# A change to a kernel

A Trainium2 kernel in raw Bass. Each change is traced through the code before it is run; then its result is given, and at the end why.

## The inputs

From the reference program:

~~~python
D_MODEL = 1024
BATCH = 1
SEQ = 128
DEPTH = 2
DEC_BATCH = 1
DEC_SEQ = 128
PAST_LEN = 128
GRID_W = 64
N_EVEN = (DEPTH + 1) // 2
N_ODD = DEPTH // 2
A_W = D_MODEL // 2
DH_A = 64
H_A = A_W // DH_A
NA_KH = 8
NA_KW = 16
QCB = 16
KCB = 32
NCB = GRID_W // QCB
B_W = D_MODEL // 2
DK = 128
DV = 128
H_B = B_W // DK
CONV_K = 3
CHUNK = 64
MIX_W = A_W + B_W
IN_COLS = 3 * A_W + 4 * B_W + 4 * H_B
POOL_WINDOWS = (2, 4, 8, 16)
POOL_G = D_MODEL // len(POOL_WINDOWS)
D_FF = 7 * D_MODEL // 2
N_EXP = 8
TOP_K = 2
EPS = 1e-6
NEG_INF = -1e30
kernel_name = 'hybrid_diffusion_prefix_step'
_drawn_inputs = setup_inputs
def setup_inputs(seed: int = 0) -> dict:
    key = jax.random.key(seed)
    keys = iter(jax.random.split(key, 40))
    def nrm(shape, scale):
        return jax.random.normal(next(keys), shape, jnp.float32) * scale
    d = D_MODEL
    dt = jnp.exp(jax.random.uniform(next(keys), (N_EVEN, 2, H_B), jnp.float32, math.log(1e-3), math.log(1e-1)))
    a_log = jnp.log(jax.random.uniform(next(keys), (N_EVEN, 2, H_B), jnp.float32, 1.0, 16.0))
    return {
        'x_prompt': nrm((BATCH, SEQ, d), 1.0),
        'x_sample': nrm((DEC_BATCH, DEC_SEQ, d), 1.0),
        'cache_k_ctx': nrm((DEC_BATCH, N_EVEN, PAST_LEN, H_A, DH_A), 1.0),
        'cache_v_ctx': nrm((DEC_BATCH, N_EVEN, PAST_LEN, H_A, DH_A), 1.0),
        'state_delta': nrm((DEC_BATCH, N_EVEN, 2, H_B, DK, DV), 0.1),
        'c': nrm((DEC_BATCH, d), 1.0),
        'c_ctx': nrm((d,), 1.0),
        'w_mod': nrm((DEPTH, d, 6 * d), 0.5 * d ** -0.5),
        'b_mod': nrm((DEPTH, 6 * d), 0.02),
        'norm_g': 1.0 + nrm((DEPTH, 2, d), 0.1),
        'final_g': 1.0 + nrm((d,), 0.1),
        'w_in': nrm((N_EVEN, d, IN_COLS), d ** -0.5),
        'conv_w': nrm((N_EVEN, CONV_K, 3 * B_W), CONV_K ** -0.5),
        'a_log': a_log,
        'dt_bias': dt + jnp.log(-jnp.expm1(-dt)),
        'rpb': nrm((N_EVEN, H_A, 2 * NA_KH - 1, 2 * NA_KW - 1), 0.1),
        'o_gain': 1.0 + nrm((N_EVEN, DV), 0.1),
        'w_out': nrm((N_EVEN, MIX_W, d), MIX_W ** -0.5),
        'ffn_gate': nrm((N_EVEN, d, D_FF), d ** -0.5),
        'ffn_up': nrm((N_EVEN, d, D_FF), d ** -0.5),
        'ffn_down': nrm((N_EVEN, D_FF, d), D_FF ** -0.5),
        'pool_w': nrm((N_ODD, len(POOL_WINDOWS), POOL_G, POOL_G), POOL_G ** -0.5),
        'pool_scale': 1.0 + nrm((N_ODD, d), 0.1),
        'w_router': nrm((N_ODD, d, N_EXP), d ** -0.5),
        'moe_gate': nrm((N_ODD, N_EXP, d, D_FF), d ** -0.5),
        'moe_up': nrm((N_ODD, N_EXP, d, D_FF), d ** -0.5),
        'moe_down': nrm((N_ODD, N_EXP, D_FF, d), D_FF ** -0.5),
    }
def setup_inputs(seed=0):
    import zlib
    import numpy as np
    out = dict(_drawn_inputs(seed))
    spreads = {}
    factors = {'rpb': 32.299, 'o_gain': 3.639, 'cache_k_ctx': 3.035}
    for name, (base, spread) in spreads.items():
        noise = np.random.default_rng([zlib.crc32(name.encode()), seed]).standard_normal(out[name].shape)
        drawn = base * np.exp(spread * noise) if base else spread * noise
        out[name] = __import__('jax').numpy.asarray(drawn.astype(out[name].dtype))
    for name, factor in factors.items():
        out[name] = (out[name] * factor).astype(out[name].dtype)
    return out
~~~

## The kernel

This version passes the check below. Parts that the changes do not touch are left out, as marked.

~~~python
from contextlib import ExitStack
import concourse.bass as bass
from concourse import mybir
F32 = mybir.dt.float32
R32 = mybir.dt.float32r
I32 = mybir.dt.int32
U32 = mybir.dt.uint32
BF16 = mybir.dt.bfloat16
ALU = mybir.AluOpType
ACT = mybir.ActivationFunctionType
AX = mybir.AxisListType
P = 128
D = 1024
KT = D // P
NB = 2
H_A, DH_A, A_W = 8, 64, 512
H_B, DK, B_W = 4, 128, 512
GRID_W = 64
# ... lines 19 to 22 left out
NC = D_FF // 512
N_EXP = 8
# ... lines 25 to 29 left out
SPLIT = 3
# ... lines 31 to 38 left out
MOE = FFN + UNITS_E
TOK = 32
POS_G = (3, 2, 4, 2, 3, 3, 3, 2)
POS_RANK = (0, 7, 1, 6, 2, 3, 4, 5)
RANK_CAP = tuple(TOK * POS_G[POS_RANK.index(r)] for r in range(N_EXP))
G_SUM = tuple(sum(POS_G[:i]) for i in range(N_EXP + 1))
REGION = 3 * P
# ... lines 46 to 51 left out
PASS_CHUNKS = 2 * G_SUM[N_EXP]
# ... lines 53 to 58 left out
def part_at(i, phase, g):
    return 4 * G_SUM[i] + PHASES.index(phase) * POS_G[i] + g
def chunk_at(i, c, g):
    return 2 * G_SUM[i] + c * POS_G[i] + g
UNIT_OF = {unit_at(i, ph, u): (i, ph, u) for i in range(N_EXP) for ph in (*PHASES, "D0", "D1")
           for u in range(3 if ph == "D1" else 4)}
PARTS = [(i, ph, g) for i in range(N_EXP) for ph in PHASES for g in range(POS_G[i])]
COUNTED = []
# ... lines 67 to 69 left out
PASS_COUNTED = COUNTED[-1]
STORES = tuple(4 if g == 2 else 8 for g in POS_G)
STORE_SUM = tuple(sum(STORES[:i]) for i in range(N_EXP + 1))
# ... lines 73 to 75 left out
def splits(a, b):
    return [("split", i) for i in range(a, b)]
ORDER = (mods(0) + splits(0, WOUT) + mods(1) + mods(2) + splits(WOUT, WOUT + 2) + mods(3) + mods(4) + splits(WOUT + 2, MOE)
         + mods(5))
AT = {unit: n for n, unit in enumerate(ORDER)}
FFN_N = AT["split", FFN]
MOE_N = len(ORDER)
assert MOE_N % RAW == 0 and UNITS_E % RAW == 0 and FFN % SPLIT == 0 and MOE % SPLIT == 0
# ... lines 84 to 102 stand in the diff
    shape = list(ap.shape)
    shape.insert(axis, n)
    return ap.unsqueeze(axis).broadcast_to(shape)
def build(nc, x_prompt, x_sample, cache_k, cache_v, state0, c, c_ctx, w_mod, b_mod, norm_g, final_g,
          w_in, conv_w, a_log, dt_bias, rpb, o_gain, w_out, ffn_gate, ffn_up, ffn_down, pool_w,
          pool_scale, w_router, moe_gate, moe_up, moe_down,
          y_prompt, y_sample, new_k, new_v, new_state):
    top = ExitStack()
    with top:
# ... lines 112 to 114 left out
        rows_io = nc.dram_tensor("rows_io", (N_EXP * REGION, D), F32, kind="Internal").ap()
        gate_rows = nc.dram_tensor("gate_rows", (4, NB, D), F32, kind="Internal").ap()
        raw_full = [top.enter_context(nc.semaphore(f"raw_full{i}")) for i in range(RAW)]
        ps = top.enter_context(nc.psum_tensor("ps", [P, 8, 512], F32))
# ... lines 119 to 136 left out
        ones = sbuf(top, "ones", [P])
# ... lines 138 to 156 left out
        R = sbuf(mixer, "R", [16, P])
# ... lines 158 to 191 left out
        gate_bc = sbuf(tail, "gate_bc", [2, NB, D])
        tmp = sbuf(tail, "tmp", [NB, 512])
# ... lines 194 to 206 left out
        band = sbuf(tail, "band", [4, P])
# ... lines 208 to 212 left out
        yrow = sbuf(tail, "yrow", [D])
        xrow = sbuf(tail, "xrow", [D])
        finalg = sbuf(tail, "finalg", [D])
        hm = sbuf(tail, "hm", [4, 512])
        iota = sbuf(tail, "iota", [P])
        sup = sbuf(tail, "sup", [P])
        w_rt = sbuf(tail, "w_rt", [KT, 32])
        rt = sbuf(tail, "rt", [16, NB, N_EXP])
# ... lines 221 to 231 left out
        ffT0 = sbuf(tail, "ffT0", [4, 512])
        tail.close()
        ring = (*(flat2(ring_a[:, 2 * k:2 * k + 2].rearrange("p a j n -> p a (j n)")) for k in range(3)),
                ring_b[:, 0],
                *(flat2(raw[:, 2 * k:2 * k + 2].rearrange("p a j n -> p a (j n)")) for k in range(3)),
                ring_b[:, 1])
        ring_full = (s["ring0"], s["ring1"], s["ring2"], s["ring3"], raw_full[0], raw_full[2], raw_full[4], s["ring7"])
        ring_base = (0, 0, 0, 0, *[16 * (MOE_N // RAW)] * 3, 0)
        sgm = gate_bc[:, 0].rearrange("p b (h n) -> p (b h) n", n=512)
        ffT = (ffT0, xn1.rearrange("p b (h n) -> p (b h) n", n=512))
        counted_base = SPLIT + MOE
        hbase = NB * NC
# ... lines 244 to 250 stand in the diff
        mrow0 = M1[:, 0:4].rearrange("p a n -> p (a n)")
        mrow1 = CTa[:, 12:16].rearrange("p a n -> p (a n)")
        mrows = (mrow0, mrow1, mrow1, mrow0, mrow0, sg[:, 0])
        block = top.enter_context(nc.Block())
        def flat(t):
            return t.rearrange("p a b -> p (a b)")
        def load(sp, s0, slot, src):
            sp.wait_ge(s["lo_ready"], s0 - RAW + 1)
            sp.dma_start(raw[:, slot % RAW], src).then_inc(raw_full[slot % RAW], 16)
        def load_unit(sp, unit, src):
            n = AT[unit]
            if n >= RAW:
                kind, i = ORDER[n - RAW]
                sp.wait_ge(s["lo_ready" if kind == "split" else "mod_used"], i + 1)
# ... lines 265 to 268 left out
        def split_hi(act, i, slot, w, turn):
            act.wait_ge(raw_full[slot % RAW], 16 * turn)
            act.wait_ge(s["weights_used"], i + 1)
            nc.scalar.activation(w_hi[:, w % SPLIT], raw[:, slot % RAW], ACT.Copy).then_inc(s["hi_ready"], 1)
        def split_lo(dve, i, slot, w):
            dve.wait_ge(s["hi_ready"], i + 1)
            nc.vector.tensor_tensor(w_lo[:, w % SPLIT], raw[:, slot % RAW], w_hi[:, w % SPLIT].bitcast(F32),
                                    ALU.subtract).then_inc(s["lo_ready"], 1)
        def unit_hi(act, i):
            n = AT["split", i]
# ... lines 279 to 285 left out
        def multiply(pe, i, k, xh, xl, kt0, banks, start, stop, ready=None, done=False):
            pe.wait_ge(s["lo_ready"], i + 1)
            for b, bank in banks:
                cut = slice(b * P, b * P + P)
# ... lines 290 to 309 left out
            last.then_inc(s["weights_used"], 1)
        @block.sync
        def _(sp):
            for part, src in ((rowsA[0:8, :], c_ctx.rearrange("(k p) -> k p", p=P)),
# ... lines 314 to 318 left out
                sp.dma_start(part, src).then_inc(s["rows_loaded"], 16)
# ... lines 320 to 441 left out
            passes = nc.sync.value_load(npass[0:1, 0:1], min_val=1, max_val=3)
# ... lines 443 to 453 left out
        def _(pool):
            steps = [0]
            def step(ins):
                steps[0] += 1
                ins.then_inc(s["pool_step"], 1)
                pool.wait_ge(s["pool_step"], steps[0])
# ... lines 460 to 473 left out
            for r in range(NROW):
                cut = slice(r * GRID_W, (r + 1) * GRID_W)
# ... lines 476 to 497 left out
            nc.gpsimd.tensor_copy(attn[:, :, :], rep(sm[:, 8], 2, P)).then_inc(s["grep_ready"], 1)
# ... lines 499 to 522 left out
            for d in range(2):
                cut = LT.rearrange("p (b d h) n -> p b d h n", b=NB, d=2)[strips[1 - d], :, d, :, strips[d]]
# ... lines 525 to 529 left out
            pool.wait_ge(s["m1_turned"], 20)
            pool.wait_ge(s["kdf_ready"], 1)
            pool.wait_ge(s["ktok_saved"], 1)
            for d in range(2):
                nc.gpsimd.tensor_tensor(CTa[:, 4 * d:4 * d + 4], b_ch[:, 8:10].rearrange("p a (c n) -> p (a c) n", n=P),
                                        rep(sm[:, 13, 4 * d:4 * d + 4], 2, P), ALU.mult).then_inc(s["kd_ready"], 1)
            def store_gates(n, first, count):
                pool.wait_ge(s["gate_rows_saved"], n)
                cut = slice(2 * (first % 2), 2 * (first % 2) + 2 * count)
                pool.dma_start(gate_rows[first:first + count].rearrange("i b (t p) -> t (i b) p", p=P), grow[0:KT, cut])\
                    .then_inc(s["gate_rows_stored"], 16)
                pool.wait_ge(s["gate_rows_stored"], 16 * n)
            def fetch_gate(i):
                for b in range(NB):
                    pool.dma_start(gate_bc[:, i % 2, b], gate_rows[i, b].partition_broadcast(P))\
                        .then_inc(s["gate_b" if i % 2 else "gate_a"], 16)
            store_gates(1, 0, 2)
            pool.wait_ge(s["qs_turned"], 1)
            fetch_gate(0)
            fetch_gate(1)
            pool.wait_ge(s["y_turned"], 2)
            pool.wait_ge(s["kv_stored"], 32)
            pool.wait_ge(s["state_stored"], 16)
# ... lines 553 to 564 left out
            nc.gpsimd.tensor_tensor(band[:, :, :], band[:, :, :], rep(ident[:, :], 1, 4), ALU.subtract).then_inc(s["band_ready"], 1)
# ... lines 566 to 575 left out
            for r in range(N_EXP):
                last = nc.gpsimd.memset(caps[:, r:r + 1], float(RANK_CAP[r]))
            step(last)
            nc.gpsimd.iota(iota[:, :], pattern=[[1, P]], base=0, channel_multiplier=0,
                           allow_small_or_imprecise_dtypes=True).then_inc(s["band_ready"], 1)
            pool.wait_ge(s["poolw_loaded"], 32)
            pool.wait_ge(s["scp_ready"], 2)
            for b, w in ((1, poolw1), (0, poolw0)):
                nc.gpsimd.tensor_tensor(w[:, :, :], poolw0[:, :, :], rep(scp[:, 2, :, b], 2, POOL_G), ALU.mult)\
                    .then_inc(s["poolw_scaled"], 1)
            store_gates(2, 2, 1)
            pool.wait_ge(s["x_updated"], 2)
            fetch_gate(2)
            pool.wait_ge(s["route_ready"], 1)
            pool.wait_ge(s["rows_cleared"], 16)
            for b in range(NB):
                pool.wait_ge(s["tokens_saved"], b + 1)
                for i in range(2):
                    nc.gpsimd.indirect_dma_start(rows_io[:, :], bass.IndirectOffsetOnAxis(ap=slot[:, i, b:b + 1], axis=0),
                                                 htok[:, b], None).then_inc(s["rows_sent"], 16)
            store_gates(3, 3, 1)
            pool.wait_ge(s["x_updated"], 4)
            fetch_gate(3)
            def fetch_rows(dst, i, b, name):
                nc.gpsimd.indirect_dma_start(dst, None, rows_io[:, :],
                                             bass.IndirectOffsetOnAxis(ap=kept[:, i, b:b + 1], axis=0)).then_inc(s[name], 16)
            pool.wait_ge(s["route_ready"], 2)
# ... lines 603 to 615 stand in the diff
            def step(ins):
                steps[0] += 1
                ins.then_inc(s["act_step"], 1)
                act.wait_ge(s["act_step"], steps[0])
            def fetch(dst, src, name):
                act.dma_start(dst, src).then_inc(s[name], 16)
            act.wait_ge(s["rows_turned"], 1)
            nc.scalar.activation(csil[:, :], ps[:, 7, 0:16], ACT.Silu).then_inc(s["csil_ready"], 1)
            def copy_rows(g, bank):
                act.wait_ge(s["mod_used"], MOD_KT * (g + 1))
                nc.scalar.activation(mrows[g], ps[:, bank, :], ACT.Copy).then_inc(s["mod_rows_copied"], 1)
            def norm(i):
                xn = xn0 if i == 0 else xn1
                for b in range(NB):
                    if i == 0:
                        act.wait_ge(s["x_loaded"], 32)
                    else:
                        act.wait_ge(s["x_updated"], 2 * i - 1 + b)
                    step(nc.scalar.activation(xn[:, b], x[:, b], ACT.Square, accum_out=sumsq[:, b:b + 1]))
                    nc.scalar.activation(std[:, b:b + 1], sumsq[:, b:b + 1], ACT.Sqrt, scale=1.0 / D, bias=eps[:, 0:1])\
                        .then_inc(s["std_ready"], 1)
            def preload(func, i):
                nc.scalar.activation(junk[:, i:i + 1], eps[:, :], func)
            def modulate(m, i, hTf, hTh=None):
                for b in range(NB):
                    act.wait_ge(s["xn_turned"], 2 * m + b + 1)
# ... lines 642 to 645 left out
                    last.then_inc(s["hT_by_scalar"], 1)
                    if hTh is None:
                        continue
                    act.wait_ge(s["hT_by_scalar"], 2 * m + b + 1)
                    act.wait_ge(s["hT_by_vector"], 2 * m + b + 1)
                    nc.scalar.activation(hTh[:, :, b * P:b * P + P], hTf[:, :, b * P:b * P + P], ACT.Copy)\
                        .then_inc(s["h_hi_ready"], 1)
            norm(0)
            copy_rows(0, 0)
            act.wait_ge(s["scp_ready"], 1)
            modulate(0, 0, hTf0, hTh0)
            def copy_proj(i):
                kind, _ = WIN_ORDER[i]
                act.wait_ge(s["weights_used"], used(2 * i + 1))
# ... lines 660 to 668 left out
                nc.scalar.activation(out, src, ACT.Copy, scale=scale).then_inc(s["proj_saved"], 1)
# ... lines 670 to 675 left out
            act.wait_ge(s["soft_in"], 1)
            act.wait_ge(s["small_loaded"], 64)
# ... lines 678 to 680 left out
            nc.scalar.activation(sm[:, 4], sm[:, 3], ACT.Ln, bias=1.0).then_inc(s["softplus_l"], 1)
# ... lines 682 to 687 left out
            act.wait_ge(s["k_turned"], 1)
# ... lines 689 to 791 left out
            def save_gates(n, bank, first, count):
# ... lines 793 to 795 left out
                cut = slice(2 * (first % 2), 2 * (first % 2) + 2 * count)
# ... lines 797 to 804 left out
            for b in range(NB):
                nc.scalar.activation(hTh1[:, :, b * P:b * P + P], ps[:, 2 * b:2 * b + 2, :].rearrange("p a (c n) -> p (a c) n", n=P),
                                     ACT.Copy).then_inc(s["yT_hi"], 1)
# ... lines 808 to 813 left out
            act.wait_ge(s["state_stored"], 16)
# ... lines 815 to 817 left out
            act.dma_start(rows_io.rearrange("(p k) (h n) -> p (k h) n", p=P, n=512), rep(zeros, 1, 2 * REGION * N_EXP // P))\
                .then_inc(s["rows_cleared"], 16)
            def ffn_silu(i_gate):
                act.wait_ge(s["weights_used"], used(i_gate))
                for b in range(NB):
                    nc.scalar.activation(sg[:, b], ps[:, 2 * b, :], ACT.Silu).then_inc(s["silu_ready"], 1)
            def ffn_hidden(c):
                for b in range(NB):
                    act.wait_ge(s["h_turned"], NB * c + b + 1)
                    nc.scalar.activation(hcTh[:, :, b * P:b * P + P], ps[:, 2 * b + 1, :].rearrange("p (t n) -> p t n", n=P),
                                         ACT.Copy).then_inc(s["hc_hi"], 1)
# ... lines 829 to 845 left out
            for b in range(NB):
                act.wait_ge(s["pooled"], 2 * b + 2)
                nc.scalar.activation(hTf1[:, 4:8, b * P:b * P + P], ps[:, 1 - b].rearrange("p (t n) -> p t n", n=P), ACT.Copy)\
                    .then_inc(s["yp_by_scalar"], 1)
# ... lines 850 to 852 left out
            preload(ACT.Exp, 1)
            def save_tokens(b):
                act.wait_ge(s["htok_turned"], b + 1)
                nc.scalar.activation(htok[:, b], ps[:, 4 + 2 * b:6 + 2 * b, :], ACT.Copy).then_inc(s["tokens_saved"], 1)
            save_tokens(0)
            save_tokens(1)
            act.wait_ge(s["mask_ready"], 2)
            nc.scalar.activation(rt[:, 5, :, 1:2], rt[:, 5, :, 0:1], ACT.Exp).then_inc(s["route_exp"], 1)
            preload(ACT.Silu, 2)
            def save_rows(p, i):
                act.wait_ge(s["xg_turned"], N_EXP * p + i + 1)
                q, n = i % 2, TOK * POS_G[i]
                nc.scalar.activation(hTf1[:, :, q * P:q * P + n].rearrange("p (a c) n -> p a c n", c=4),
                                     ps[:, 6:8, :].rearrange("p a (c n) -> p a c n", n=P)[:, :, :, 0:n], ACT.Copy)\
                    .then_inc(s["xg_hi"], 1)
            def save_hidden(p, i, c):
                w = WIDTH[c]
                for g in range(POS_G[i]):
                    at = chunk_at(i, c, g)
                    act.wait_ge(s["h_turned"], hbase + PASS_CHUNKS * p + at + 1)
                    nc.scalar.activation(ffT[c][:, g, 0:w], ps[:, 6 + at % 2, 0:w], ACT.Copy).then_inc(s["hc_hi"], 1)
            def gate_silu(p, i, c):
                w = WIDTH[c]
                act.wait_ge(s["h_ready"], hbase + PASS_CHUNKS * p + chunk_at(i, c, 0))
                for g in range(POS_G[i]):
                    part = part_at(i, f"G{c}", g)
                    act.wait_ge(s["part_done"], PASS_PARTS * p + part + 1)
# ... lines 880 to 887 stand in the diff
                act.wait_ge(s["y_saved"], N_EXP * p + i + 2)
                rows_e = rows_io.rearrange("(e r) n -> e r n", r=REGION)
                for g in range(POS_G[i]):
                    row = TOK * POS_G[i] * p + TOK * g
                    if g == 2 and POS_G[i] == 3:
                        for j in range(4):
                            act.dma_start(rows_e[e, bass.ds(row, TOK), 256 * j:256 * j + 256],
                                          yrow[TOK * j:TOK * j + TOK, 512:768]).then_inc(s["rows_stored"], 16)
                        continue
                    for h in range(2):
                        j = 2 * (g % 2) + h
                        act.dma_start(rows_e[e, bass.ds(row, TOK), 512 * h:512 * h + 512],
                                      yrow[TOK * j:TOK * j + TOK, 512 * (g // 2):512 * (g // 2) + 512])\
# ... lines 901 to 906 stand in the diff
            experts = [0]
            for r in POS_RANK[1:]:
                experts.append(nc.scalar.value_load(order[0:1, r:r + 1], min_val=0, max_val=N_EXP - 1))
            passes = nc.scalar.value_load(npass[0:1, 0:1], min_val=1, max_val=3)
            with act.Fori(0, passes) as p:
                for i in range(N_EXP):
                    if i:
                        save_hidden(p, i - 1, 1)
                    gate_silu(p, i, 0)
                    if i:
                        store_result(p, i - 1, experts[i - 1])
                    save_hidden(p, i, 0)
# ... lines 919 to 934 stand in the diff
            VT = nc.vector.tensor_tensor
            def step(ins):
                steps[0] += 1
                ins.then_inc(s["dve_step"], 1)
                dve.wait_ge(s["dve_step"], steps[0])
            dve.wait_ge(s["rows_turned"], 2)
            dve.wait_ge(s["csil_ready"], 1)
# ... lines 942 to 946 left out
            def save_cols(g, bank):
                dve.wait_ge(s["mod_cols_turned"], g + 1)
                first = (0, 16, 32, 56, 72, None)[g]
                cuts = (((slice(48, 56), slice(0, 2)), (slice(88, 96), slice(2, 4))) if g == 5 else
                        ((slice(first, first + 16), slice(0, 4)),))
                for cut, j in cuts:
                    last = VT(mcol_all[:, cut, :].rearrange("p (j t) b -> p j t b", t=4),
                              ps[:, bank, :].rearrange("p (t j w) -> p j t w", j=4, w=32)[:, j, :, 0:NB],
                              rep(flat(bcol)[:, cut].rearrange("p (j t) -> p j t", t=4), 3, NB), ALU.add)
                last.then_inc(s["mod_cols_saved"], 1)
            def scales(i, saved):
                dve.wait_ge(s["mod_cols_saved"], saved)
                c = 24 * (i % 2) + 8
                step(nc.vector.scalar_tensor_tensor(scp[:, i], mcol[:, i // 2, c:c + 8], 1.0,
                                                    rep(ng_cols[:, i], 2, NB), ALU.add, ALU.mult))
            def inverse_length(i, b):
                dve.wait_ge(s["std_ready"], 2 * i + b + 1)
                step(nc.vector.reciprocal(rstd[:, b:b + 1], std[:, b:b + 1]))
            def norm(i):
                xn = xn0 if i == 0 else xn1
                for b in range(NB):
                    inverse_length(i, b)
                    nc.vector.tensor_scalar(xn[:, b], x[:, b], rstd[:, b:b + 1], None, ALU.mult).then_inc(s["xn_ready"], 1)
            def modulate(m, i, hTf, hTh=None, hTl=None):
                for b in range(NB):
                    dve.wait_ge(s["xn_turned"], 2 * m + b + 1)
# ... lines 973 to 976 left out
                    last.then_inc(s["hT_by_vector"], 1)
                for b in range(NB if hTh is not None else 0):
                    dve.wait_ge(s["h_hi_ready"], 2 * m + b + 1)
                    VT(hTl[:, :, b * P:b * P + P], hTf[:, :, b * P:b * P + P], hTh[:, :, b * P:b * P + P].bitcast(F32),
                       ALU.subtract).then_inc(s["h_lo_ready"], 1)
# ... lines 982 to 984 left out
            dve.sem_inc(s["scp_ready"], 1)
# ... lines 986 to 992 left out
            dve.wait_ge(s["small_loaded"], 64)
            step(VT(col(0).rearrange("p (b n) -> p b n", b=NB), ab[:, :, 0:8], rep(dtb[:, :], 1, NB), ALU.add))
            nc.vector.tensor_scalar(col(2), col(0), 0.0, None, ALU.max)
            nc.vector.scalar_tensor_tensor(col(1), col(0), -1.0, col(0), ALU.mult, ALU.max).then_inc(s["soft_in"], 1)
            dve.wait_ge(s["softplus_l"], 1)
            dve.wait_ge(s["soft_in"], 1)
            nc.vector.tensor_scalar(col(9), col(6), 0.5, 0.5, ALU.mult, ALU.add).then_inc(s["g_ready"], 1)
            step(VT(col(7), col(2), col(4), ALU.add))
            nc.vector.scalar_tensor_tensor(col(8).rearrange("p (b n) -> p b n", b=NB), col(7).rearrange("p (b n) -> p b n", b=NB),
                                           -1.0, rep(sm[:, 5, 0:8], 1, NB), ALU.mult, ALU.mult).then_inc(s["g_ready"], 1)
# ... lines 1003 to 1019 left out
            for b in range(NB):
                dve.wait_ge(s["gcrow_turned"], b + 1)
                for d in range(2):
                    cut = slice(8 * b + 4 * d, 8 * b + 4 * d + 4)
# ... lines 1024 to 1055 left out
            for b in range(NB):
                cut = slice(8 * b, 8 * b + 8)
# ... lines 1058 to 1063 left out
            nc.vector.scalar_tensor_tensor(qv, qv, DK ** -0.5, inv[:, 0:8], ALU.mult, ALU.mult).then_inc(s["qn_ready"], 1)
# ... lines 1065 to 1074 left out
            for b in range(NB):
                dve.wait_ge(s["qk_turned"], b + 1)
                for d in range(2):
                    cut = slice(8 * b + 4 * d, 8 * b + 4 * d + 4)
# ... lines 1079 to 1090 left out
            def update_level(l):
                dve.wait_ge(s["xx_saved"], 4 * l + 4)
                for g in range(4):
                    cut = slice(4 * g, 4 * g + 4)
# ... lines 1095 to 1100 left out
                        nc.vector.tensor_scalar(LT[part, cut, strips[1 - g % 2]], out[part], -1.0, None, ALU.mult).then_inc(s["xx_saved"], 1)
# ... lines 1102 to 1107 left out
            for b in range(NB):
                for d in range(2):
                    cut = slice(8 * b + 4 * d, 8 * b + 4 * d + 4)
# ... lines 1111 to 1139 left out
            nc.vector.tensor_scalar(sm[:, 15, 0:8], sm[:, 14, 0:8], 1.0 / DK, EPS, ALU.mult, ALU.add).then_inc(s["yss_ready"], 1)
# ... lines 1141 to 1155 left out
            def update_half(i, b, h):
                cut = slice(512 * h, 512 * h + 512)
# ... lines 1158 to 1192 left out
            dve.sem_inc(s["scp_ready"], 1)
# ... lines 1194 to 1209 left out
            for b in range(NB):
                inverse_length(2, b)
                nc.vector.tensor_scalar(bandr[:, b], band[:, :, :], rstd[:, b:b + 1], None, ALU.mult).then_inc(s["bandr_ready"], 1)
            for b in range(NB):
                dve.wait_ge(s["pooled"], 2 * b + 1)
                nc.vector.tensor_copy(hTf1[:, 0:4, b * P:b * P + P], ps[:, 2 * b].rearrange("p (t n) -> p t n", n=P))\
                    .then_inc(s["yp_by_vector"], 1)
            dve.wait_ge(s["gate_a"], 64)
            for b in range(NB):
                dve.wait_ge(s["pool_mixed"], b + 1)
                step(update_half(2, b, 0))
                update_half(2, b, 1).then_inc(s["x_updated"], 1)
                dve.wait_ge(s["x_updated"], 4 + b + 1)
# ... lines 1223 to 1225 left out
            dve.wait_ge(s["logits_turned"], 1)
            nc.vector.tensor_copy(lg, ps[:, 0, 0:256]).then_inc(s["logits_saved"], 1)
            dve.wait_ge(s["logits_turned"], 2)
# ... lines 1229 to 1240 left out
            dve.sem_inc(s["mask_ready"], 1)
            VT(rt[:, 5, :, 0:1], rt[:, 1, :, 1:2], rt[:, 1, :, 0:1], ALU.subtract).then_inc(s["mask_ready"], 1)
            dve.wait_ge(s["pos_turned"], 1)
            step(VT(rt[:, 11], ps[:, 1, 0:16].rearrange("p (b e) -> p b e", b=NB), rep(rowbase[:, :], 1, NB), ALU.add))
            def select():
                for b in range(NB):
                    nc.vector.tensor_scalar(sel[:, b], iota[:, :], rt[:, 11, b, 0:1], rt[:, 7, b, 0:1], ALU.is_equal, ALU.mult)\
                        .then_inc(s["sel_ready"], 1)
            select()
            for i in range(2):
                last = VT(rt[:, 8 + i], rt[:, 3 + i], rt[:, 11], ALU.mult)
            step(last)
            step(nc.vector.tensor_reduce(rt[:, 13, 0, 0:4], rt[:, 8:10].rearrange("p i b e -> p (i b) e"), AX.X, ALU.add))
            nc.vector.tensor_copy(slot.rearrange("p i b -> p (i b)"), rt[:, 13, 0, 0:4]).then_inc(s["route_ready"], 1)
            count, key, rank, ranked, by_rank, over = (rk[:, i] for i in range(6))
            step(nc.vector.tensor_copy(count, ps[:, 1, 16:24]))
            step(nc.vector.scalar_tensor_tensor(key, count, float(N_EXP), keybase[:, :], ALU.mult, ALU.add))
            step(VT(pick[:, 0], rep(key, 1, N_EXP), rep(key, 2, N_EXP), ALU.is_gt))
            step(nc.vector.tensor_reduce(rank, pick[:, 0], AX.X, ALU.add))
            step(VT(hot[:, :, :], rep(rank, 1, N_EXP), rep(iota[:, 0:N_EXP], 2, N_EXP), ALU.is_equal))
            VT(pick[:, 0], hot[:, :, :], rep(iota[:, 0:N_EXP], 1, N_EXP), ALU.mult)
            step(VT(pick[:, 1], hot[:, :, :], rep(count, 1, N_EXP), ALU.mult))
            nc.vector.tensor_reduce(ranked, pick[:, 0], AX.X, ALU.add)
            step(nc.vector.tensor_reduce(by_rank, pick[:, 1], AX.X, ALU.add))
            nc.vector.tensor_copy(order[:, :], ranked)
            step(VT(over, by_rank, caps[:, :], ALU.is_gt))
            step(nc.vector.tensor_reduce(rt[:, 12, 0, 0:1], over, AX.X, ALU.max))
            nc.vector.tensor_scalar(npass[:, :], rt[:, 12, 0, 0:1], 2.0, 1.0, ALU.mult, ALU.add).then_inc(s["route_ready"], 1)
            dve.wait_ge(s["route_exp"], 1)
            step(nc.vector.tensor_scalar(rt[:, 5, :, 2:3], rt[:, 5, :, 1:2], 1.0, None, ALU.add))
            step(nc.vector.reciprocal(rt[:, 5, :, 3:4], rt[:, 5, :, 2:3]))
            step(VT(rt[:, 5, :, 4:5], rt[:, 5, :, 3:4], rt[:, 5, :, 1:2], ALU.mult))
# ... lines 1273 to 1278 stand in the diff
            gate_kept = rt[:, 14, 1, 0:4].rearrange("p (i b) -> p i b", i=2)
            gate_late, apart = rt[:, 15, 0, 0:2], rt[:, 15, 0, 2:4]
            moved = rt[:, 15, 1, 0:4].rearrange("p (i b) -> p i b", i=2)
            VT(apart, at[:, 1], at[:, 0], ALU.subtract)
            step(VT(gate_final, final, rt[:, 5, :, 3:5].rearrange("p b i -> p i b"), ALU.mult))
            VT(gate_kept, rt[:, 5, :, 3:5].rearrange("p b i -> p i b"), gate_final, ALU.subtract)
            VT(gate_late, gate_final[:, 0], gate_final[:, 1], ALU.add)
            step(VT(moved, final, rep(apart, 1, 2), ALU.mult))
            VT(at_kept[:, 0], at[:, 0], moved[:, 0], ALU.add)
# ... lines 1288 to 1293 stand in the diff
                for g in range(POS_G[i]):
                    part, at = part_at(i, f"U{c}", g), chunk_at(i, c, g)
                    dve.wait_ge(s["part_done"], PASS_PARTS * p + part + 1)
                    dve.wait_ge(s["silu_ready"], hbase + PASS_CHUNKS * p + at + 1)
                    VT(hm[:, g, 0:w], sgm[:, g, 0:w], ps[:, part % 4, 0:w], ALU.mult).then_inc(s["h_ready"], 1)
            dve.wait_ge(s["route_ready"], 2)
            passes = nc.vector.value_load(npass[0:1, 0:1], min_val=1, max_val=3)
            dve.wait_ge(s["rows_cleared"], 16)
            with dve.Fori(0, passes) as p:
# ... lines 1303 to 1305 left out
                dve.wait_ge(s["xg_turned"], N_EXP * p + 1)
                nc.vector.tensor_scalar(rt[:, 11, :, 0:1], rt[:, 11, :, 0:1], float(TOK * POS_G[0]), None, ALU.subtract)\
                    .then_inc(s["sel_ready"], 1)
                dve.wait_ge(s["sel_ready"], (NB + 1) * p + NB + 1)
                select()
            dve.wait_ge(s["gate_b"], 64)
            dve.wait_ge(s["picked"], 64)
            for b in range(NB):
                acc = picked[b][:, 0]
                step(nc.vector.tensor_scalar(acc, acc, rt[:, 14, 1, b:b + 1], None, ALU.mult))
# ... lines 1316 to 1326 stand in the diff
                nc.vector.scalar_tensor_tensor(xn1[:, b], x[:, b], rstd[:, b:b + 1], finalg[:, :], ALU.mult, ALU.mult)\
                    .then_inc(s["y_ready"], 1)
        @block.tensor
        def _(pe):
            MM = nc.tensor.matmul
            def turn(out, src, n=P):
                return nc.tensor.transpose(out, src, ident[0:n, 0:n])
            pe.sem_inc(s["weights_used"], SPLIT)
            pe.wait_ge(s["consts_ready"], 1)
            pe.wait_ge(s["rows_loaded"], 96)
            turn(ps[:, 7, 0:92], rowsA[0:92, :], 92).then_inc(s["rows_turned"], 1)
            turn(ps[:, 6, 128:224], rowsB[0:96, :], 96).then_inc(s["rows_turned"], 1)
            def mod_product(i, bank):
# ... lines 1340 to 1342 left out
                for j in range(4):
                    last = MM(ps[32 * j:32 * j + 32, bank, :], cstat[:, kt, :], raw[:, n % RAW, j, :],
                              start=kt == 0, stop=kt == MOD_KT - 1)
                last.then_inc(s["mod_used"], 1)
            def turn_cols(g, bank):
                pe.wait_ge(s["mod_rows_copied"], g + 1)
                for t in range(4):
                    last = turn(ps[:, bank, t * P:t * P + P], mrows[g][:, t * P:t * P + P])
                last.then_inc(s["mod_cols_turned"], 1)
            def turn_xn(m, nidx, xn):
                for b in range(NB):
                    pe.wait_ge(s["xn_ready"], 2 * nidx + b + 1)
                    for t in range(KT):
                        last = turn(ps[:, 4 + 2 * b + t // 4, (t % 4) * P:(t % 4 + 1) * P], xn[:, b, t * P:t * P + P])
                    last.then_inc(s["xn_turned"], 1)
# ... lines 1358 to 1364 left out
            pe.wait_ge(s["small_loaded"], 64)
            pe.wait_ge(s["cols_saved"], 1)
            for b in range(NB):
                pe.wait_ge(s["hT_by_scalar"], b + 1)
                pe.wait_ge(s["hT_by_vector"], b + 1)
# ... lines 1370 to 1372 left out
            pe.wait_ge(s["h_lo_ready"], 2)
            pe.wait_ge(s["mod_cols_saved"], 1)
            for i, (kind, _) in enumerate(WIN_ORDER):
                b0 = 4 * (i % 2)
                if i >= 2:
                    pe.wait_ge(s["proj_saved"], i - 1)
                for h in range(2):
# ... lines 1380 to 1383 left out
                    pe.wait_ge(s["lo_ready"], n + 1)
# ... lines 1385 to 1393 left out
                    last.then_inc(s["weights_used"], 1)
            pe.wait_ge(s["proj_saved"], 7)
# ... lines 1396 to 1461 left out
            for b in range(NB):
                for h in range(H_A):
                    at = 4 * (h % 2) + h // 2
                    cut = slice(h * DH_A, h * DH_A + DH_A)
# ... lines 1466 to 1713 left out
            def gather(p):
                pe.wait_ge(s["sel_ready"], (NB + 1) * p + NB)
                pe.wait_ge(s["hc_hi"], hbase + PASS_CHUNKS * p)
                for t in range(KT):
                    for b in range(NB):
                        last = MM(ps[:, 6 + t // 4, (t % 4) * P:(t % 4 + 1) * P], htok[:, b, t * P:t * P + P], sel[:, b],
                                  start=b == 0, stop=b == NB - 1)
                last.then_inc(s["xg_turned"], 1)
# ... lines 1722 to 1730 left out
            def product(p, i, phase, between=None):
                w, q = WIDTH[int(phase[1])], i % 2
                for kt in range(KT):
# ... lines 1734 to 1737 left out
                    for g in range(POS_G[i]):
# ... lines 1739 to 1745 left out
                        if kt == KT - 1:
                            last.then_inc(s["part_done"], 1)
                    if kt % 2 == 1 and kt < KT - 1:
                        last.then_inc(s["weights_used"], 1)
                    if between is not None:
                        between(kt)
            def turn_hidden(p, i, c, g):
                at = chunk_at(i, c, g)
                pe.wait_ge(s["h_ready"], hbase + PASS_CHUNKS * p + at + 1)
                pe.wait_ge(s["hc_hi"], hbase + PASS_CHUNKS * p + at - 1)
                for t in range(WIDTH[c] // P):
                    last = turn(ps[:, 6 + at % 2, t * P:t * P + P], hm[:, g, t * P:t * P + P])
                last.then_inc(s["h_turned"], 1)
# ... lines 1759 to 1763 left out
            def down_product(p, i, c):
                groups, per = POS_G[i], WIDTH[c] // P
                pe.wait_ge(s["hc_hi"], hbase + PASS_CHUNKS * p + chunk_at(i, c, groups - 1) + 1)
                if c == 0:
                    pe.wait_ge(s["y_saved"], N_EXP * p + i + 1)
                for l in range(4 * per):
# ... lines 1770 to 1775 left out
                    for g in range(groups):
                        cut = slice(t * P + TOK * j, t * P + TOK * j + TOK)
# ... lines 1778 to 1782 left out
                        for h in range(2):
                            k = 2 * (g % 2) + h
                            last = MM(ps[TOK * k:TOK * k + TOK, 4 + g // 2, :], ffT[c][:, g, cut],
                                      wt[:, 512 * h:512 * h + 512], start=st, stop=en)
                    if l % 4 == 3:
                        last.then_inc(s["weights_used"], 1)
# ... lines 1789 to 1793 left out
            pe.wait_ge(s["mod_cols_saved"], 6)
            turn_gates(3, 3, 0)
            pe.wait_ge(s["tokens_saved"], 2)
            gather(0)
            pe.wait_ge(s["route_ready"], 2)
            passes = nc.tensor.value_load(npass[0:1, 0:1], min_val=1, max_val=3)
            with pe.Fori(0, passes) as p:
                pe.wait_ge(s["xg_hi"], N_EXP * p + 1)
                for i in range(N_EXP):
                    product(p, i, "G0", turns(p, i - 1, 1) if i else None)
                    if i:
                        down_product(p, i - 1, 1)
                    product(p, i, "U0")
                    product(p, i, "G1", turns(p, i, 0))
                    down_product(p, i, 0)
                    product(p, i, "U1", rows_between(p, i + 1))
                    if i < N_EXP - 1:
# ... lines 1811 to 1818 stand in the diff
_OUTS = [(1, 128, 1024), (1, 128, 1024), (1, 1, 128, 8, 64), (1, 1, 128, 8, 64), (1, 1, 2, 4, 128, 128)]
def kernel(**inputs):
    import numpy as _np
    import concourse.bacc as _bacc
    from concourse import mybir as _mybir
    from concourse.bass_utils import run_bass_kernel_spmd as _run
    nc = _bacc.Bacc("TRN2", target_bir_lowering=False, num_devices=1, dynamic_dma_scratch_size=1024)
# ... lines 1826 to 1835 left out
~~~

## The check

Each version is built for the chip and then run in the instruction-level simulator with its race detector on. The run must end, and the outputs must be finite and agree with the reference within bounds. A version can fail by a data race, a semaphore race, a deadlock, NaN or inf, wrong values, a read of memory that it has not written, or a refusal by the build. The simulator fills memory that was never written with NaN and refuses most reads of bytes that still belong to an earlier tile.

## Change 1, to the kernel above

~~~diff
--- before.py
+++ after.py
@@ -84,19 +84,19 @@
 WIN_ORDER = (("b", 3), ("b", 4), ("b", 5), ("aq", 0), ("ak", 1), ("av", 2), ("z", 6))
 SEMS = """ab_turned act_step attn_masked attn_turned attnT_saved band_ready bandr_ready bias_loaded block_done
 cache_loaded cols_saved consts_ready conv_done conv_mid conv_sum csil_ready ct_ready decay_ready diff_ready
-dve_step egc_ready finalg_loaded g_ready gate_a gate_b gate_rows_saved gate_rows_stored gate_rows_turned
-gc_saved gc_turned gcrow_turned grep_ready h_hi_ready h_lo_ready h_ready h_turned hc_hi hc_lo hi_ready
-hT_by_scalar hT_by_vector htok_turned k_saved k_turned kd_ready kdf_ready kn_ready ks_turned ktok_saved
-ktok_turned kv_stored L_beta L_masked L_turned late0 late1 len_diag len_inverse len_turned lo_ready
-logits_saved logits_turned LT_saved m1_saved m1_turned mask_ready mod_cols_saved mod_cols_turned
-mod_rows_copied mod_used mx_ready o_b_turned o_turned oa_ready p_exp p_in p_turned part_done pgate_ready
-picked pool_mixed pool_step pooled poolw_loaded poolw_scaled pos_turned proj_saved pT_saved qk_turned
-qn_ready qs_turned rhs_ready ring0 ring1 ring2 ring3 ring7 route_exp route_ready rows_cleared rows_done
-rows_kept rows_loaded rows_sent rows_stored rows_turned rq_ready scores_turned scp_ready sel_ready
-silu_ready silu_z small_loaded soft_in softplus_l sq_ready ss_turned state_stored state_turned std_ready
-tokens_saved v_turned vnew_saved vnew_turned weights_used x_loaded x_updated xg_hi xg_turned xn_ready
-xn_turned xrow_loaded xt_saved xt_turned xx_saved xx_turned y_ready y_saved y_stored y_turned yb_ready
-yp_by_scalar yp_by_vector yss_ready ystd_ready yT_hi yT_lo""".split()
+dve_step egc_ready finalg_loaded g_ready gate_a gate_b gate_halves gate_rows_saved gate_rows_stored
+gate_rows_turned gc_saved gc_turned gcrow_turned grep_ready h_hi_ready h_lo_ready h_ready h_turned hc_hi
+hc_lo hi_ready hT_by_scalar hT_by_vector htok_turned k_saved k_turned kd_ready kdf_ready kn_ready ks_turned
+ktok_saved ktok_turned kv_stored L_beta L_masked L_turned late_saved late_sel late_turned len_diag
+len_inverse len_turned lo_ready logits_saved logits_turned LT_saved m1_saved m1_turned mask_ready
+mod_cols_saved mod_cols_turned mod_rows_copied mod_used mx_ready o_b_turned o_turned oa_ready p_exp p_in
+p_turned part_done pgate_ready picked pool_mixed pool_step pooled poolw_loaded poolw_scaled pos_turned
+proj_saved pT_saved qk_turned qn_ready qs_turned rhs_ready ring0 ring1 ring2 ring3 ring7 route_exp
+route_ready rows_cleared rows_kept rows_loaded rows_sent rows_stored rows_turned rq_ready scores_turned
+scp_ready sel_ready silu_ready silu_z small_loaded soft_in softplus_l sq_ready ss_turned state_stored
+state_turned std_ready tokens_saved v_turned vnew_saved vnew_turned weights_used x_loaded x_updated xg_hi
+xg_turned xn_ready xn_turned xrow_loaded xt_saved xt_turned xx_saved xx_turned y_gated y_placed y_ready
+y_saved y_stored y_turned yb_ready yp_by_scalar yp_by_vector yss_ready ystd_ready yT_hi yT_lo""".split()
 def flat2(t):
     return t.rearrange("p a b -> p (a b)")
 def rep(ap, axis, n):
@@ -244,7 +244,8 @@
         at_kept = rt[:, 12, 1, 0:6].rearrange("p (i b) -> p i b", i=3)
         spare = ring[0].rearrange("p (v n) -> p v n", n=D)
         picked = (spare[:, 0:2], spare[:, 2:4])
-        late = (flat2(tmp), xrow[:, :])
+        late_row, late_col = band, tmp[:, 0].rearrange("p (v n) -> p v n", n=P)
+        gate_half = (ring[1][:, 0:512], ring[1][:, 512:1024])
         bandr = hc.rearrange("p b (g n) -> p b g n", n=P)
         lg = tmp[:, 0, 0:256]
         zeros = hm[:, 0]
@@ -603,13 +604,24 @@
             passes = nc.gpsimd.value_load(npass[0:1, 0:1], min_val=1, max_val=3)
             pool.wait_ge(s["route_ready"], 3)
             pool.wait_ge(s["rows_kept"], passes)
-            step(nc.gpsimd.tensor_tensor(flat2(rt[:, 12])[:, 8:14], flat2(rt[:, 12])[:, 8:14], ones[:, 0:6], ALU.mult))
+            same = flat2(rt[:, 12])[:, 8:12]
+            step(nc.gpsimd.tensor_tensor(same, same, ones[:, 0:4], ALU.mult))
             for b in range(NB):
                 for i in range(2):
                     fetch_rows(picked[b][:, i], i, b, "picked")
-            pool.wait_ge(s["rows_done"], 1)
-            for b in range(NB):
-                fetch_rows(late[b], 2, b, f"late{b}")
+            pool.wait_ge(s["gate_b"], 64)
+            pool.wait_ge(s["picked"], 64)
+            pool.wait_ge(s["h_ready"], passes * PASS_CHUNKS + hbase)
+            step(nc.gpsimd.tensor_tensor(same, same, ones[:, 0:4], ALU.mult))
+            for b in range(NB):
+                for j in range(4):
+                    cut = slice(TOK * j, TOK * j + TOK)
+                    last = nc.gpsimd.tensor_copy(gate_half[b][cut], gate_bc[cut, 1, b, 512 * (j % 2):512 * (j % 2) + 512])
+                    if j < 3:
+                        step(last)
+                    else:
+                        last.then_inc(s["gate_halves"], 1)
+                        pool.wait_ge(s["gate_halves"], b + 1)
         @block.scalar
         def _(act):
             steps = [0]
@@ -880,8 +892,7 @@
                     nc.scalar.activation(sgm[:, g, 0:w], ps[:, part % 4, 0:w], ACT.Silu).then_inc(s["silu_ready"], 1)
             def store_result(p, i, e):
                 act.wait_ge(s["weights_used"], counted_base + PASS_COUNTED * p + COUNTED[unit_at(i, "D1", 2)])
-                if i:
-                    act.wait_ge(s["rows_stored"], 16 * (STORE_SUM[N_EXP] * p + STORE_SUM[i]))
+                act.wait_ge(s["rows_stored"], 16 * (STORE_SUM[N_EXP] * p + STORE_SUM[i] + 1))
                 w = {2: 512, 3: 768, 4: 1024}[POS_G[i]]
                 nc.scalar.activation(yrow[:, 0:w], ps[:, 4:6, :].rearrange("p a n -> p (a n)")[:, 0:w], ACT.Copy)\
                     .then_inc(s["y_saved"], 1)
@@ -901,6 +912,7 @@
                             .then_inc(s["rows_stored"], 16)
             fetch(finalg[:, :], final_g.partition_broadcast(P), "finalg_loaded")
             act.sem_inc(s["y_saved"], 1)
+            act.sem_inc(s["rows_stored"], 16)
             save_gates(3, 3, 3, 1)
             save_rows(0, 0)
             act.wait_ge(s["route_ready"], 2)
@@ -919,16 +931,18 @@
                     gate_silu(p, i, 1)
                     if i < N_EXP - 1:
                         save_rows(p, i + 1)
-                act.wait_ge(s["rows_stored"], 16 * (STORE_SUM[N_EXP] * p + STORE_SUM[N_EXP - 1]))
+                act.wait_ge(s["rows_stored"], 16 * (STORE_SUM[N_EXP] * p + STORE_SUM[N_EXP - 1] + 1))
                 act.wait_ge(s["weights_used"], counted_base + PASS_COUNTED * p + COUNTED[unit_at(N_EXP - 1, "D0", 3)])
                 act.sem_inc(s["rows_kept"], 1)
                 save_hidden(p, N_EXP - 1, 1)
+                act.wait_ge(s["late_turned"], p + 1)
+                nc.scalar.activation(late_col, ps[:, 0, :].rearrange("p (v n) -> p v n", n=P), ACT.Copy).then_inc(s["late_saved"], 1)
+                save_rows(p + 1, 0)
                 store_result(p, N_EXP - 1, experts[N_EXP - 1])
-                act.wait_ge(s["rows_stored"], 16 * (STORE_SUM[N_EXP] * p + STORE_SUM[N_EXP]))
-                save_rows(p + 1, 0)
-            act.sem_inc(s["rows_done"], 1)
             preload(ACT.Sqrt, 3)
             norm(4)
+            act.wait_ge(s["rows_stored"], passes * (16 * STORE_SUM[N_EXP]) + 16)
+            preload(ACT.Sqrt, 3)
         @block.vector
         def _(dve):
             steps = [0]
@@ -1273,6 +1287,12 @@
             step(VT(rt[:, 8:10].rearrange("p i b e -> p (i b) e"), rt[:, 3:5].rearrange("p i b e -> p (i b) e"),
                     rep(hot[:, POS_RANK[N_EXP - 1]], 1, 4), ALU.mult))
             step(nc.vector.tensor_reduce(rt[:, 13, 1, 0:4], rt[:, 8:10].rearrange("p i b e -> p (i b) e"), AX.X, ALU.add))
+            last_start = rt[:, 12, 0, 1:2]
+            step(nc.vector.tensor_scalar(last_start, ranked[:, POS_RANK[N_EXP - 1]:POS_RANK[N_EXP - 1] + 1], float(REGION), None, ALU.mult))
+            step(nc.vector.scalar_tensor_tensor(last_start, rt[:, 12, 0, 0:1], 2.0 * TOK * POS_G[N_EXP - 1], last_start,
+                                                ALU.mult, ALU.add))
+            step(nc.vector.scalar_tensor_tensor(rt[:, 13, 1, 0:4], rt[:, 13, 0, 0:4], last_start, rt[:, 13, 1, 0:4],
+                                                ALU.is_ge, ALU.mult))
             final = rt[:, 13, 1, 0:4].rearrange("p (i b) -> p i b", i=2)
             at = rt[:, 13, 0, 0:4].rearrange("p (i b) -> p i b", i=2)
             gate_final = rt[:, 14, 0, 0:4].rearrange("p (i b) -> p i b", i=2)
@@ -1288,6 +1308,15 @@
             VT(at_kept[:, 1], at[:, 1], moved[:, 1], ALU.subtract)
             step(VT(at_kept[:, 2], at[:, 1], moved[:, 0], ALU.subtract))
             nc.vector.tensor_copy(kept[:, :, :], at_kept).then_inc(s["route_ready"], 1)
+            place = rt[:, 14, 0, 4:8].rearrange("p (h b) -> p h b", h=2)
+            step(nc.vector.tensor_scalar(place[:, 0], at_kept[:, 2], last_start, None, ALU.subtract))
+            step(nc.vector.tensor_scalar(place[:, 1], place[:, 0], float(TOK), float(TOK), ALU.is_ge, ALU.mult))
+            step(VT(place[:, 0], place[:, 0], place[:, 1], ALU.add))
+            step(nc.vector.tensor_scalar(place[:, 1], place[:, 0], float(TOK), None, ALU.add))
+            for b in range(NB):
+                for h in range(2):
+                    nc.vector.tensor_scalar(late_row[:, 2 * b + h], iota[:, :], place[:, h, b:b + 1], gate_late[:, b:b + 1],
+                                            ALU.is_equal, ALU.mult).then_inc(s["late_sel"], 1)
             def hidden(p, i, c):
                 w = WIDTH[c]
                 dve.wait_ge(s["h_turned"], hbase + PASS_CHUNKS * p + chunk_at(i, c, 0))
@@ -1316,11 +1345,18 @@
                 step(nc.vector.scalar_tensor_tensor(acc, picked[b][:, 1], rt[:, 14, 1, 2 + b:3 + b], acc, ALU.mult, ALU.add))
                 step(VT(acc, acc, gate_bc[:, 1, b], ALU.mult))
                 step(VT(x[:, b], x[:, b], acc, ALU.add))
-            for b in range(NB):
-                dve.wait_ge(s[f"late{b}"], 16)
-                step(VT(late[b], late[b], gate_bc[:, 1, b], ALU.mult))
-                nc.vector.scalar_tensor_tensor(x[:, b], late[b], rt[:, 15, 0, b:b + 1], x[:, b], ALU.mult, ALU.add)\
-                    .then_inc(s["x_updated"], 1)
+            dve.wait_ge(s["weights_used"], passes * PASS_COUNTED + counted_base)
+            for b in range(NB):
+                dve.wait_ge(s["gate_halves"], b + 1)
+                VT(ffT0[:, b], gate_half[b], ps[:, 4, :], ALU.mult).then_inc(s["y_gated"], 1)
+            for b in range(NB):
+                for h in range(2):
+                    half = x[:, b, 512 * h:512 * h + 512]
+                    dve.wait_ge(s["y_placed"], 2 * b + h + 1)
+                    last = VT(half, half, ps[:, (2 * b + h + 1) % 4, :], ALU.add)
+                    if h == 0:
+                        step(last)
+                last.then_inc(s["x_updated"], 1)
             dve.wait_ge(s["finalg_loaded"], 16)
             for b in range(NB):
                 inverse_length(4, b)
@@ -1811,8 +1847,18 @@
                         pe.wait_ge(s["xg_hi"], N_EXP * p + i + 2)
                 for g in range(POS_G[N_EXP - 1]):
                     turn_hidden(p, N_EXP - 1, 1, g)
+                pe.wait_ge(s["late_sel"], 2 * NB)
+                for v in range(2 * NB):
+                    last = turn(ps[:, 0, v * P:v * P + P], late_row[:, v])
+                last.then_inc(s["late_turned"], 1)
+                gather(p + 1)
                 down_product(p, N_EXP - 1, 1)
-                gather(p + 1)
+                pe.wait_ge(s["late_saved"], p + 1)
+            for b in range(NB):
+                pe.wait_ge(s["y_gated"], b + 1)
+                for h in range(2):
+                    MM(ps[:, (2 * b + h + 1) % 4, :], late_col[:, 2 * b + h], ffT0[:, b], start=True, stop=True)\
+                        .then_inc(s["y_placed"], 1)
 _INS = ["x_prompt", "x_sample", "cache_k_ctx", "cache_v_ctx", "state_delta", "c", "c_ctx", "w_mod", "b_mod", "norm_g",
         "final_g", "w_in", "conv_w", "a_log", "dt_bias", "rpb", "o_gain", "w_out", "ffn_gate", "ffn_up", "ffn_down",
         "pool_w", "pool_scale", "w_router", "moe_gate", "moe_up", "moe_down"]
~~~

### Trace

1. Hunks in order.
   - SEMS: drops `late0 late1 rows_done`; adds `gate_halves late_saved late_sel late_turned y_gated y_placed`.
   - Aliases: `late_row` = `band`, `late_col` = `tmp[:, 0]`, `gate_half` = two 512-column slices of `ring[1]`.
   - Pool: `same` shrinks to 4 columns; the late row fetches go; eight partition-block copies fill `gate_half`.
   - ACT: `rows_stored` gets a base of 16; in the pass tail, a bank 0 copy to `late_col` and `save_rows(p + 1, 0)` come before the last `store_result`; the last wait moves behind `norm(4)`.
   - DVE: `last_start`, a narrowed `final`, `place`, four `late_row` writes, a tail from bank 4, and adds from banks 1, 2, 3, 0.
   - PE: transposes of `late_row` to bank 0, `gather(p + 1)` before the last `down_product`, and four placing matmuls.

2. Names. The removed semaphores have no remaining printed use, and all six new ones are in SEMS. `late_row` is [4,128], `late_col` is 512 columns viewed as [4,128], and each `gate_half` is 512 wide. The matmul is K=128, M=128, N=512, one bank. Pool touches only SBUF. Each DVE add or multiply has one PSUM input. No operand breaks a rule.

3. Does the narrowed `final` select the right rows? `last_start` = expert id × 384 plus `over` × 2 × 32 × 2. With `passes` = 1 + 2·over, the last pass has p = 0 or 2, and `store_result` starts its rows at 64·p = 0 or 128. These agree. `final` keeps a choice only if its expert matches and its row is at least `last_start`. Earlier rows of that expert are fetched through `kept`. Settled by arithmetic.

4. Does `place` match bank 4's layout? In `down_product`, k = 2*(g % 2) + h puts group g, half h on partitions 32k. Slot 5 gives place 5, and h = 1 gives 37. Slot 40 gives 40 + 32 = 72, then 104: group 1, row 8, halves at 64 and 96. `gate_half` block j takes gate columns 512*(j % 2), the same half. A token that is not late has gate 0 and adds nothing. POS_G[7] = 2 fills all 128 partitions, so no unwritten row enters the sum. The values hold.

5. Are the DVE inputs complete? Each `place` line is in `step`, which waits. `gate_late` has no increment, but `step(VT(moved...))` and later steps follow it on the strict FIFO engine. `at_kept[:, 2]` is also stepped. Pool rewrites `flat2(rt[:, 12])[:, 8:12]` after `route_ready` 3, while `place` reads columns 12 and 13. Shrinking `same` keeps the two apart.

6. Who else uses `band` and `tmp`? `band` is read by the `bandr` products before the pooling update, earlier on DVE with completed semaphores between. `lg` lies in `tmp[:, 0]`; DVE passes `logits_turned` 2 before `late_sel`. PE waits `late_sel` 4, and ACT writes `late_col` after `late_turned`. PE waits `late_saved` p + 1 before leaving each pass, so its later reads see the copy.

7. Is bank 0 free for the transposes? For i = 7, parts start at 4·20 = 80: G0 in banks 0,1; U0 in 2,3; G1 84,85 in 0,1; U1 86,87 in 2,3. `turn_hidden` waits for `h_ready` of both chunks, which follows both `silu_ready`. All four banks have been read. The next pass's part 0 in bank 0 follows `late_saved`.

8. Is the moved gather safe? It waits `hc_hi >= hbase + PASS_CHUNKS * (p + 1)`, the last save of the pass, so banks 6 and 7 are free. ACT does `save_hidden`, the `late_col` copy, `save_rows(p + 1, 0)`, then `store_result`. PE does turns, gather, then `down_product` in bank 4, which for c = 1 waits on `hc_hi` and not on `y_saved`. No cycle forms. `save_rows` overwrites columns last used by expert 6, whose matmuls precede the gather's in PE order. Next-pass row work waits for `xg_hi` 8(p + 1) + 1. Closed.

9. Counts on `rows_stored`: after the base 16, the waits at p = 0 are 16 for i = 0 and 16·9 for i = 1, as STORES[0] = 8. Each equals everything issued so far, so partial DMA completions cannot meet it early. The final wait adds all passes plus 16.

10. Is `ring[1]` free when Pool writes it? A pass has 8·23 = 184 units, a multiple of 8. If units are laid in execution order, the last expert ends with D0 in slots 5,6,7,0, U1 in 1 to 4 and D1 in 5,6,7. The kept wait on D0 unit 3 for `ring[0]` agrees. U1 is consumed before the last `h_ready`, on which Pool waits. `unit_at` and the load lines are left out.

11. Can the last store race with the `picked` fetch? It writes rows from `last_start` on; `kept` replaces exactly those rows by the token's other row. Disjoint.

12. Tail: DVE waits for the full `weights_used` before writing `ffT0`, so its last matmul read is over. `y_gated` orders the placing matmuls and `y_placed` each add. DVE reads bank 1 while PE writes bank 2, different banks. `norm(4)` overwrites `xn1` only after `x_updated` 7, beyond the last read of `ffT[1]`.

13. Does anything order the two readers of bank 4? ACT's last `store_result` reads `ps[:, 4:6]` cut to 512 columns, which is bank 4, after D1 unit 2. DVE's `VT(ffT0[:, b], gate_half[b], ps[:, 4, :], ALU.mult)` starts from the same final `weights_used`; `gate_halves` does not depend on `y_saved`. The reads are unordered and likely simultaneous. Both only read, so data are not in conflict. The Trainium skill's PSUM page says that ACT and DVE reads of one bank and quadrant at once raise PSUM_COLLISION on silicon. Whether the simulator's detector counts read against read is not shown by the printed code.

14. Weighing: values, counts and order of every write close. The exposed access is the double read of bank 4. As a data race it lacks a writer, since PE's next write to bank 4 would come only in another pass, after `y_saved`; as a bank conflict it stays a real risk. The riskiest new write, the bank 0 transposes, is closed by `pe.wait_ge(s["late_saved"], p + 1)` and the `h_ready` waits. The forecast leans to a pass, with the bank conflict as the main alternative.

Verdict before the run: it passes the check (chance of passing: 60 in 100).

### Result

The version failed with a data race.

~~~text
PsumBankConflict: PSUM bank conflict (core 0): DVE READ(ps) and the earlier Activation READ(ps) both use PSUM bank 4, partitions 0-31, and nothing orders them: the earlier instruction is Activation instruction #427 and engine DVE is only synchronized with Activation instructions through #424.
Prior Instruction I-4611 : ACT Activation wait:S[rows_stored]>=R[Activation_tmp_4582] out=[dt.float32@yrow_set:[[1024, 128], [1, 512]]] in=[dt.float32@ps_set+2048:[[4096, 128], [1, 512]], 0, 1, 0] func=ActivationFunctionType.Copy  update:S[y_saved]++1
Current Instruction I-5637 : DVE TensorTensor wait:S[gate_halves]>=1 out=[dt.float32@ffT0_set:[[2048, 128], [1, 512]]] in=[dt.float32@ring_a_set+4096:[[12288, 128], [1, 512]], dt.float32@ps_set+2048:[[4096, 128], [1, 512]]] op=AluOpType.mult  update:S[y_gated]++1
~~~

## Trying a fix

Step 13 found it: the message's ACT Copy into `yrow` is the last `store_result`, its DVE TensorTensor the first `ffT0` product, both in bank 4. A repair can make DVE wait for all `y_saved` increments: 1 base plus N_EXP per pass.

~~~diff
--- before.py
+++ after.py
@@ -1347,4 +1347,5 @@
                 step(VT(x[:, b], x[:, b], acc, ALU.add))
             dve.wait_ge(s["weights_used"], passes * PASS_COUNTED + counted_base)
+            dve.wait_ge(s["y_saved"], passes * N_EXP + 1)
             for b in range(NB):
                 dve.wait_ge(s["gate_halves"], b + 1)
~~~

`y_saved` reaches 1 + 8 per pass only when the last ACT copy out of bank 4 completes, so both DVE products follow it. ACT reaches that copy without `y_gated`, `y_placed` or the last `x_updated`, so no cycle forms, and the target equals the final count. Later reads of banks 0 to 3 are ordered through PE. The remaining risk is a fault hidden behind this one, in the `ring[1]` reuse or the final values. Chance of passing: 85 in 100.

The patched version passed the check.

The run passed, so the added wait on `y_saved` clears the reported conflict and exposes no second one; the patched version was not run on a chip. It cures the fault: the ordering is real, and both `ffT0` products now start after the last bank 4 copy. It gives up only their overlap with that copy, which the bank could not allow, and keeps the whole change.

## Why change 1 failed

The deciding rule, in the message and on the Trainium skill's PSUM page, is that two engines on one bank and quadrant need an order, two reads included. Before the change the DVE tail read no PSUM: it multiplied `late[b]`, rows fetched to SBUF, so the ACT copy was the last pass's one reader of bank 4.

On a chip the skill page records error 1004 and mostly wrong data when such reads overlap. Overlap is likely, since both can start after the same matmuls.

The trace in hindsight. Step 13 found the pair and the missing order, and cited the skill page that makes simultaneous reads a collision. Step 14 kept the bank conflict as a risk, but set it beside "As a data race it lacks a writer" and weighed the case as a pass; that weighing was wrong, since the check counts read against read. The missing order was visible: the DVE wait names `weights_used`, and ACT raises `y_saved` only when the copy completes.

Step 12 compared DVE's add in bank 1 for b = 0 with only the next matmul, in bank 2. The later matmuls go to banks 3 and 0, and each add follows its own `y_placed`, so the finding holds.

To carry over. When a change lets a second engine read a PSUM bank directly, check that its read is ordered after the matmul that filled the bank, and also ordered, before or after, with every read that another engine makes of that bank in the same quadrants; two such readers need an order though neither writes.
